# A change to a kernel

A Trainium2 kernel in raw Bass. Each change is traced through the code before it is run; then its result is given, and at the end why.

## The inputs

From the reference program:

~~~python
D_MODEL = 1024
BATCH = 1
SEQ = 1024
DEPTH = 1
CHUNK = 128
A_WIDTH = D_MODEL
A_GROUPS = 8
A_GROUP_DIM = A_WIDTH // A_GROUPS
N_HEADS = 16
HEAD_DIM = 64
B_WIDTH = N_HEADS * HEAD_DIM
DILATED_PATTERNS = ((128, 1), (512, 4), (2048, 16))
BLOCK = 128
N_BRANCHES = 2
EPS = 1e-6
NEG_INF = -1e30
IN_COLS = 3 * A_WIDTH + 4 * B_WIDTH + N_BRANCHES * D_MODEL
DEPTH_2 = 2
N_A = DEPTH_2 // 2
N_B = DEPTH_2 - N_A
EXPAND = 2
D_INNER = EXPAND * D_MODEL
SSM_HEAD_DIM = 64
SSM_HEADS = D_INNER // SSM_HEAD_DIM
N_GROUPS = 4
HEADS_PER_GROUP = SSM_HEADS // N_GROUPS
D_STATE = 128
CONV_K = 4
CONV_DIM = D_INNER + 2 * N_GROUPS * D_STATE
IN_PROJ_DIM = 2 * D_INNER + 2 * N_GROUPS * D_STATE + SSM_HEADS
DT_MIN = 0.001
DT_MAX = 0.1
SB_HEAD_DIM = 64
SB_HEADS = D_MODEL // SB_HEAD_DIM
SB_WIDTH = SB_HEADS * SB_HEAD_DIM
SB_BLOCK = 128
PLE_DIM = 256
NORM_EPS = 1e-6
_drawn_inputs = setup_inputs
def setup_inputs(seed=0):
    out = dict(first_inputs(seed))
    for name, value in second_inputs(seed + 1).items():
        if name != "x":
            out[name + "_2"] = value
    return out
def setup_inputs(seed=0):
    import zlib
    import numpy as np
    out = dict(_drawn_inputs(seed))
    spreads = {}
    factors = {'g_v': 6.271,
     'm_conv_b_2': 5.911,
     'kv_norm_2': 4.08,
     'k_norm_2': 8.0,
     's_norm_2': 4.242,
     'q_norm_2': 8.0,
     'ple_norm_2': 5.928}
    for name, (base, spread) in spreads.items():
        noise = np.random.default_rng([zlib.crc32(name.encode()), seed]).standard_normal(out[name].shape)
        drawn = base * np.exp(spread * noise) if base else spread * noise
        out[name] = __import__('jax').numpy.asarray(drawn.astype(out[name].dtype))
    for name, factor in factors.items():
        out[name] = (out[name] * factor).astype(out[name].dtype)
    return out
~~~

## The kernel

This version passes the check below. Parts that the changes do not touch are left out, as marked.

~~~python
from contextlib import ExitStack
import numpy as np
import concourse.bass as bass
from concourse import mybir
F32 = mybir.dt.float32
F32R = mybir.dt.float32r
ALU = mybir.AluOpType
ACT = mybir.ActivationFunctionType
P = 128
S = 1024
DM = 1024
KT = DM // P
NC = S // P
H = 512
EPS = 1e-6
HEADS = 16
HD = 64
PAIRS = HEADS // 2
NEG = -1e30
GROUPS = 4
GT = 4
# ... lines 22 to 38 left out
class Kernel:
    def __init__(self, nc, ctx, io):
        self.nc, self.io = nc, io
        self.taken = []
        def sb(name, shape, dt=F32):
            return ctx.enter_context(nc.sbuf_tensor(name, shape, dt))
        self.ones = sb("ones", [P, P])
        self.ident = sb("ident", [P, P])
# ... lines 47 to 54 left out
        self.whi = sb("whi", [P, 2, 8, P], F32R)
        self.wlo = sb("wlo", [P, 2, 8, P], F32R)
        self.w_land = [ctx.enter_context(nc.semaphore(f"w_land{s}")) for s in range(2)]
        self.w_hi = ctx.enter_context(nc.semaphore("w_hi"))
        self.w_lo = ctx.enter_context(nc.semaphore("w_lo"))
    def semaphores(self, prefix):
        def sem(name):
            self.taken.append(self.nc.alloc_semaphore(prefix + name))
# ... lines 63 to 68 left out
    def gain(self, name, k):
        return self.vec[:, VEC[name] + k:VEC[name] + k + 1]
# ... lines 71 to 76 left out
        n0, count = FIRST[stage], STAGES[stage]
# ... lines 78 to 82 left out
    def split_hi(self, act, lap, s):
        act.wait_ge(self.w_land[s], 16 * lap + 16)
        act.activation(self.whi[:, s, :, :], self.wraw[:, s, :, :], ACT.Copy).then_inc(self.w_hi, 1)
    def split_lo(self, dve, lap, s):
        dve.wait_ge(self.w_hi, 2 * lap + (s + 1))
        dve.tensor_tensor(self.wlo[:, s, :, :], self.wraw[:, s, :, :],
                          self.whi[:, s, :, :].bitcast(F32), ALU.subtract).then_inc(self.w_lo, 1)
    def products(self, pe, out, s, w0, k, xhi, xlo, half, start, stop):
        cols = slice(half * H, half * H + H)
        pe.matmul(out, self.whi[:, s, w0, :], xhi[:, k, cols], start=start, stop=False)
        pe.matmul(out, self.whi[:, s, w0, :], xlo[:, k, cols], start=False, stop=False)
        return pe.matmul(out, self.wlo[:, s, w0, :], xhi[:, k, cols], start=False, stop=stop)
    def dense(self, pe, out, s, xhi, xlo, x_ready=None):
        for k in range(KT):
            if x_ready is not None:
                pe.wait_ge(x_ready, k + 1)
# ... lines 99 to 104 stand in the diff
            act.activation(xhi[:, k, :], src[:, k, :], ACT.Copy).then_inc(done, 1)
        else:
            act.activation(xhi[:, k, :], src[:, k, :], ACT.Copy, scale=self.gain(gain, k)).then_inc(done, 1)
    def tile_lo(self, dve, xlo, xhi, src, k, gain, hi_done, done):
        dve.wait_ge(hi_done, k + 1)
        high = xhi[:, k, :].bitcast(F32)
        if gain is None:
            dve.tensor_tensor(xlo[:, k, :], src[:, k, :], high, ALU.subtract).then_inc(done, 1)
        else:
            dve.scalar_tensor_tensor(xlo[:, k, :], src[:, k, :], self.gain(gain, k), high,
                                     ALU.mult, ALU.subtract).then_inc(done, 1)
# ... lines 116 to 165 left out
def stage_v(K, block, D, x_sb, xhi, xlo, vN):
    nc, n0 = K.nc, FIRST["v"]
    with ExitStack() as ctx:
        sem = K.semaphores("v_")
        turned = ctx.enter_context(nc.psum_tensor("v_turned", [P, S], F32))
        sums = ctx.enter_context(nc.psum_tensor("v_sums", [P, H], F32))
        scaled = ctx.enter_context(nc.sbuf_tensor("v_scaled", [P, 2, S], F32))
        x_hi, x_lo, sq_done, acc_done = sem("x_hi"), sem("x_lo"), sem("sq"), sem("acc")
        sums_done, root_done, rtok_done = sem("sums"), sem("root"), sem("rtok")
        spread_done, r_done = sem("spread"), sem("r")
        mm, evac, gelu, vsq, vacc = sem("mm"), sem("evac"), sem("gelu"), sem("vsq"), sem("vacc")
# ... lines 177 to 197 left out
        def _(pe):
            pe.wait_ge(const_land, 48)
            def input_tile(s, k):
                pe.wait_ge(x_lo, k + 1)
# ... lines 202 to 232 left out
            def tile(n, s):
                pe.wait_ge(K.w_lo, n + (n0 + 1))
                pe.wait_ge(evac, n - 1)
                K.dense(pe, D[:, s, :], s, xhi, xlo).then_inc(mm, 1)
# ... lines 237 to 329 left out
def stage_ug(K, block, before, D, xhi, xlo, vN, yhi, ylo):
    nc, io, n0 = K.nc, K.io, FIRST["ug"]
    ends, steps = before
    with ExitStack() as ctx:
# ... lines 334 to 341 left out
        mm, u_scaled, g_scaled, u_gelu, g_silu = sem("mm"), sem("us"), sem("gs"), sem("gelu"), sem("silu")
        ws_land, bs_land, select_go = sem("ws_land"), sem("bs_land"), sem("select_go")
        wm_done, v_scaled, mix, biased, uy, y_done = sem("wm"), sem("vs"), sem("mix"), sem("biased"), sem("uy"), sem("y")
        y_hi, y_lo = sem("y_hi"), sem("y_lo")
# ... lines 346 to 441 left out
    nc, n0 = K.nc, FIRST["pa"]
# ... lines 443 to 445 left out
        mm, g_scaled, g_sig, m_done, spilled = sem("mm"), sem("gs"), sem("sig"), sem("merged"), sem("spilled")
# ... lines 447 to 502 left out
        return dict(mm=mm, g_scaled=g_scaled, spilled=spilled)
# ... lines 504 to 517 left out
def half_done_slot(c, half):
    return SLOT_OF[(2 * c + half) * KT + KT - 1]
def stage_attention(K, block, before, D, xhi, xlo, stack, out, y_first, gates):
    nc, io = K.nc, K.io
    name = "att"
    n0 = FIRST[name]
    TK, TQ, TV, TG = range(4)
    with ExitStack() as ctx:
        sem = K.semaphores(name + "_")
        sb = lambda n, shape: ctx.enter_context(nc.sbuf_tensor(f"{name}_{n}", shape, F32))
# ... lines 528 to 547 left out
        dn, evac = sem("dn"), sem("evac")
# ... lines 549 to 586 left out
        def _(pool):
# ... lines 588 to 606 left out
            def split(p, c):
                K.split_lo(pool, 2 * p + (n0 // 2 + c // 2), c % 2)
# ... lines 609 to 637 left out
            pool.wait_ge(y_left, 16 * PAIRS)
        @block.tensor
        def _(pe):
            def units(p, a, b):
                for u in range(a, b):
# ... lines 643 to 649 left out
                    if k == KT - 1:
                        last.then_inc(dn, 1)
# ... lines 652 to 727 left out
        def _(act):
            def split(p, c):
                if not (isinstance(p, int) and p == 0 and c < 2):
                    act.wait_ge(dn, 8 * p + (2 * c - 2))
                K.split_hi(act, 2 * p + (n0 // 2 + c // 2), c % 2)
# ... lines 733 to 768 left out
            def pair(p, q, more):
                for slot in range(19):
# ... lines 771 to 780 left out
                    if slot == half_done_slot(0, 1) + 1:
                        split(p + 1, 2)
                    if slot == half_done_slot(1, 1) + 1:
                        split(p + 1, 3)
                    if more:
                        if slot == half_done_slot(TK, 1) + 1:
# ... lines 787 to 789 left out
                    if slot == half_done_slot(2, 1) + 1:
                        split(p + 2, 0)
# ... lines 792 to 796 left out
            split(0, 2)
            high(0, 0, TK)
            split(0, 3)
            high(0, 0, TQ)
            split(1, 0)
            for g in range(2):
# ... lines 803 to 808 stand in the diff
                cols = slice(half * H, half * H + H)
                dve.wait_ge(dn, 8 * p + (2 * c + half + 1))
                if c == TK and not (p == 0):
                    dve.wait_ge(k_lo, 2 * p)
# ... lines 813 to 815 left out
                if c == TQ and p < PAIRS:
# ... lines 817 to 820 left out
            def low_q(p, q, h):
                dve.wait_ge(q_hi, p + 1)
                rows_h = slice(HD * h, HD * h + HD)
                dve.tensor_tensor(stack[HD - HD * h:P - HD * h, q, h, :], qT[rows_h, :],
                                  stack[rows_h, q, h, :].bitcast(F32), ALU.subtract).then_inc(q_lo, 1)
# ... lines 826 to 843 left out
            def low_v(p, q, g):
# ... lines 845 to 848 left out
                dve.tensor_tensor(v1[:, q, 4 * g:4 * g + 4, 0:HD], v[:, :, HD:P],
                                  v1[:, q, 4 * g:4 * g + 4, HD:P].bitcast(F32), ALU.subtract).then_inc(v_lo, 1)
            def low_weights(p, u, g):
# ... lines 852 to 854 left out
                dve.tensor_tensor(w_low[:, n % 2, 0:cols], turned[n % 2][:, 0:cols],
                                  w_high[:, n % 2, 0:cols].bitcast(F32), ALU.subtract).then_inc(t_lo, 1)
# ... lines 857 to 895 left out
                if c == TQ:
                    for h in range(2):
                        low_q(0, 0, h)
            for g in range(2):
# ... lines 900 to 905 stand in the diff
    HALF = KT // 2
    with ExitStack() as ctx:
        sem = K.semaphores("pb_")
        D2, D3, D4 = (ctx.enter_context(nc.psum_tensor(f"pb_D{i}", [P, S], F32)) for i in (2, 3, 4))
        late = [t[:, :] for t in (D, D2, D3, D4)]
# ... lines 911 to 913 left out
        y_hi, y_lo, y_land = sem("y_hi"), sem("y_lo"), [sem(f"y_land{k}") for k in range(HALF)]
        mm, g_scaled, g_sig, prod, m_done, a_land = sem("mm"), sem("gs"), sem("sig"), sem("prod"), sem("merged"), sem("a_land")
# ... lines 916 to 933 left out
        def _(pe):
            def gate_tile(i):
                if i == 0:
                    pe.sem_inc(mm, 1)
                else:
                    pe.wait_ge(K.w_lo, 2 * i + (n0 + 1))
                    pe.wait_ge(g_scaled, i)
                    K.dense(pe, D[:, :], 0, xhi, xlo).then_inc(mm, 1)
            def early_tile(i):
# ... lines 943 to 949 stand in the diff
                    pe.wait_ge(g_scaled, HALF)
                if i == HALF + 1:
                    pe.wait_ge(prod, HALF)
                K.dense(pe, late[i - HALF], i % 2, yhi, ylo).then_inc(mm, 1)
# ... lines 954 to 959 left out
        def _(act):
            def early_tile(i):
                act.wait_ge(g_scaled, i + 1)
                act.activation(gate, gate, ACT.Sigmoid).then_inc(g_sig, 1)
                for s in range(2):
                    act.wait_ge(mm, 2 * i + s + 1)
                    K.split_hi(act, i + (n0 // 2 + 1), s)
            def late_tile(i):
                act.wait_ge(g_land[i % 2], 16 * ((i - HALF) // 2) + 16)
                act.activation(loaded_gate[i % 2], loaded_gate[i % 2], ACT.Sigmoid).then_inc(g_sig, 1)
                act.wait_ge(mm, HALF + i + 1)
                K.split_hi(act, n0 // 2 + HALF + (i - HALF) // 2 + 1, i % 2)
                for n in MERGED_PARTS[i]:
# ... lines 973 to 979 stand in the diff
                K.tile_hi(act, yhi, y, k, None, y_hi)
            for i in range(HALF):
                early_tile(i)
            for i in range(HALF, KT):
                late_tile(i)
        @block.vector
        def _(dve):
# ... lines 987 to 992 left out
            def early_tile(i):
# ... lines 994 to 996 left out
                K.split_lo(dve, i + (n0 // 2 + 1), 0)
                dve.wait_ge(mm, 2 * i + 2)
                merge_tile(i, gate, D2[:, :])
                K.split_lo(dve, i + (n0 // 2 + 1), 1)
            def late_tile(i):
                dve.wait_ge(mm, HALF + i + 1)
                merge_tile(i, loaded_gate[i % 2], late[i - HALF])
                K.split_lo(dve, n0 // 2 + HALF + (i - HALF) // 2 + 1, i % 2)
                for n in MERGED_PARTS[i]:
                    dve.wait_ge(o_hi, n + 1)
                    k = (HALF + n) % KT
# ... lines 1008 to 1014 stand in the diff
                early_tile(i)
            for i in range(HALF, KT):
                late_tile(i)
        return dict(mm=mm, prod=prod, o_lo=o_lo)
SH = 32
GH = SH // GROUPS
# ... lines 1021 to 1027 left out
class Decay:
    def __init__(self, nc, ctx, parts):
        sb = lambda n, shape, dt=F32: ctx.enter_context(nc.sbuf_tensor("decay_" + n, shape, dt))
        self.hi, self.lo, self.gain = parts
        self.tri, self.head, self.expA = sb("tri", [P, P]), sb("head", [P, 2, SH]), sb("expA", [P, SH])
def stage_out(K, block, before, f_sb, xhi, xlo, x_dram, decay):
    nc, io, n0, name = K.nc, K.io, FIRST["out"], "out"
    with ExitStack() as ctx:
        sem = K.semaphores(name + "_")
        D = ctx.enter_context(nc.psum_tensor(name + "_D", [P, 2, S], F32))
        raw = ctx.enter_context(nc.sbuf_tensor("decay_raw", [P, KT, SH], F32))
        mm, added = sem("mm"), sem("added")
        order = [(KT // 2 + i) % KT for i in range(KT)]
        sq_done, acc_done, landed, w_done = sem("sq"), sem("acc"), sem("landed"), sem("w_done")
# ... lines 1042 to 1050 left out
        def _(sp):
            sp.wait_ge(before["mm"], 3 * KT // 2)
            sp.dma_start(raw[:, :, :], io["w_dt"][:, :, :]).then_inc(landed, 16)
            sp.dma_start(decay.head[:, :, :], io["dt_head"][:, :].partition_broadcast(P)).then_inc(landed, 16)
            sp.dma_start(decay.tri[:, :], io["causal"][:, :]).then_inc(landed, 16)
# ... lines 1056 to 1068 left out
        def _(pe):
            for n in range(KT):
# ... lines 1071 to 1082 left out
                elif n < KT - 1:
                    K.dense(pe, D[:, n % 2, :], n % 2, xhi, xlo).then_inc(mm, 1)
# ... lines 1085 to 1089 left out
        def _(act):
            act.wait_ge(landed, 48)
            act.activation(decay.hi[:, :, :], raw[:, :, :], ACT.Copy).then_inc(w_done, 1)
            act.activation(decay.expA[:, :], decay.head[:, 1, :], ACT.Exp)
            for n in range(KT - 1):
# ... lines 1095 to 1097 left out
                for i in range(2):
                    if n >= 2:
                        act.wait_ge(acc_done, 2 * n + i - 3)
                    act.activation(K.sq[:, i, :] if n else accs[i][:, :], f_sb[:, n, :], ACT.Square,
                                   scale=K.gain("g_final", n) if i else 1.0).then_inc(sq_done, 1)
# ... lines 1103 to 1111 left out
def stage_ssm(K, block, before, xhi, xlo, f_sb, decay, dt, dte, acum, e_acum, e_end, acum_dram):
    nc, io, n0 = K.nc, K.io, FIRST["ssm"]
    out_mm, out_added, out_acc, x_free, add_tile = before
    with ExitStack() as ctx:
        sem = K.semaphores("ssm_")
        sb = lambda n, shape, dt=F32: ctx.enter_context(nc.sbuf_tensor("ssm_" + n, shape, dt))
        D = ctx.enter_context(nc.psum_tensor("ssm_D", [P, S], F32))
# ... lines 1119 to 1131 left out
        yhi = sb("yhi", [P, GT, S], F32R)
# ... lines 1133 to 1141 left out
        ylo = sb("ylo", [P, GT, S], F32R)
# ... lines 1143 to 1149 left out
        dn, evac = sem("dn"), sem("evac")
# ... lines 1151 to 1156 left out
        silu, yz, y_hi, y_lo = sem("silu"), sem("yz"), sem("y_hi"), sem("y_lo")
# ... lines 1158 to 1161 left out
        x_hi, x_lo, dt_mm, copied, stored = sem("x_hi"), sem("x_lo"), sem("dt_mm"), sem("copied"), sem("stored")
# ... lines 1163 to 1202 left out
        def _(pe):
# ... lines 1204 to 1283 left out
            def group(g):
# ... lines 1285 to 1330 left out
                for o in (3, 2, 0, 1):
# ... lines 1332 to 1335 left out
                    for k in range(GT - 1):
                        if o == 3:
                            pe.wait_ge(y_lo, 4 * g + (k + 1))
# ... lines 1339 to 1341 left out
                pe.wait_ge(y_lo, 4 * g + 4)
                for o in range(4):
                    out_products(o, GT - 1).then_inc(dn, 1)
                K.norm_spread(pe, pY, rtok_done, g + 1, spread_done)
                pe.wait_ge(st_done, STEPS * g + STEPS)
                for o in range(4, 2 * KT):
# ... lines 1348 to 1353 left out
                    last.then_inc(dn, 1)
# ... lines 1355 to 1357 left out
        def _(act):
            def split(g, m, outs):
                act.wait_ge(dn, OUTS * g + outs)
                K.split_hi(act, 7 * g + (n0 // 2 + m // 2), m % 2)
            def start():
                for k in range(KT):
# ... lines 1364 to 1369 left out
                    act.activation(xhi[:, k, :], f_sb[:, k, :], ACT.Copy, scale=decay.gain[:, k:k + 1]).then_inc(x_hi, 1)
                for i in range(2):
                    act.wait_ge(out_acc, 2 * (KT - 2) - 1 + i)
                    act.activation(K.sq[:, i, :], f_sb[:, KT - 1, :], ACT.Square,
                                   scale=K.gain("g_final", KT - 1) if i else 1.0).then_inc(sq_base, 1)
# ... lines 1375 to 1399 left out
            def group(g):
# ... lines 1401 to 1438 left out
                def high_y(k, cols):
                    act.sem_inc(high_go, 1)
                    return act.activation(yhi[:, k, cols], xs[:, k, cols], ACT.Copy,
# ... lines 1442 to 1446 left out
                for k in range(GT - 1):
                    act.wait_ge(yz_early, 3 * g + (k + 1))
                    high_y(k, slice(0, Y_EARLY)).then_inc(y_hi_early, 1)
                for k in range(GT - 1):
                    act.wait_ge(yz, 4 * g + (k + 1))
                    high_y(k, slice(Y_EARLY, S)).then_inc(y_hi, 1)
# ... lines 1453 to 1455 left out
                act.wait_ge(yz, 4 * g + GT)
                high_y(GT - 1, slice(0, S)).then_inc(y_hi, 1)
                square_y(2)
                square_y(GT - 1)
# ... lines 1460 to 1466 stand in the diff
            for g in range(GROUPS):
                group(g)
        @block.vector
        def _(dve):
            def split(g, m):
                K.split_lo(dve, 7 * g + (n0 // 2 + m // 2), m % 2)
            def scale(g, o, dst, half):
                cols = slice(half * H, half * H + H)
                dve.wait_ge(dn, OUTS * g + (o + 1))
# ... lines 1476 to 1481 left out
            def start():
                for k in range(KT):
                    if k == KT - 1:
                        add_tile(dve, k)
                    dve.wait_ge(x_hi, k + 1)
                    dve.scalar_tensor_tensor(xlo[:, k, :], f_sb[:, k, :], decay.gain[:, k:k + 1],
                                             xhi[:, k, :].bitcast(F32), ALU.mult, ALU.subtract).then_inc(x_lo, 1)
# ... lines 1489 to 1583 left out
            def group(g):
# ... lines 1585 to 1611 left out
                for slot in range(10):
# ... lines 1613 to 1623 left out
                    if slot == 7:
                        dve.wait_ge(y_turned, 8 * g + 7)
                        for k in range(GT - 1):
                            gate_y(k, slice(0, Y_EARLY)).then_inc(yz_early, 1)
# ... lines 1628 to 1638 left out
                for k in range(GT - 1):
                    dve.wait_ge(y_hi, 4 * g + (k + 1))
                    low_y(k, late).then_inc(y_lo, 1)
# ... lines 1642 to 1644 left out
                gate_y(GT - 1, slice(0, S)).then_inc(yz, 1)
                split(g, 11)
                dve.wait_ge(y_hi, 4 * g + GT)
                low_y(GT - 1, slice(0, S)).then_inc(y_lo, 1)
# ... lines 1649 to 1660 left out
                for j in range(KT):
                    for half in range(2):
                        cols = slice(half * H, half * H + H)
                        dve.wait_ge(dn, OUTS * g + (20 + 2 * j + half + 1))
                        dve.tensor_tensor(tmp[:, cols], banks[2 * j + half], Rg[:, cols],
# ... lines 1666 to 1672 stand in the diff
            for q in (xd, y_done, y_turned):
                dve.sem_inc(q, 1)
            start()
            for g in range(GROUPS):
                group(g)
        @block.gpsimd
        def _(pool):
            def group(g):
                for c in range(STEPS):
# ... lines 1682 to 1686 left out
                    for b in ([0, 1] if c == 0 else [c + 1] if c + 1 < NC else []):
                        pool.wait_ge(row_land[b % 2], 64 * g + (16 * (b // 2) + 16))
                        pool.sem_inc(select_go, 1)
                        pool.affine_select(out=E[b % 2], in_=E[b % 2], compare_op=ALU.is_ge, fill=NEG, base=0,
# ... lines 1691 to 1696 stand in the diff
                q_parts=16, q_square=16, q_sum=17)
def stage_embed(K, block, xhi, xlo, f_sb, unused):
    nc, io, name = K.nc, K.io, "ple0"
    n0 = FIRST[name]
    KP = 2
    with ExitStack() as ctx:
        sem = K.semaphores(name + "_")
        sb = lambda n, shape, dt=F32: ctx.enter_context(nc.sbuf_tensor(f"{name}_{n}", shape, dt))
        D = ctx.enter_context(nc.psum_tensor(name + "_D", [P, 2, S], F32))
        pP = ctx.enter_context(nc.psum_tensor(name + "_pP", [P, 2, S], F32))
        p_raw, p_hi, p_lo = unused[:, 0:KP, :], sb("p_hi", [P, KP, S], F32R), sb("p_lo", [P, KP, S], F32R)
        w_raw = unused[:, KP:2 * KP, :].rearrange("p a (b m) -> p (a b) m", m=P)
        w_raw = w_raw.rearrange("p (j k) m -> p j k m", k=KP)
        w_hi, w_lo = sb("w_hi", [P, KT, KP, P], F32R), sb("w_lo", [P, KT, KP, P], F32R)
# ... lines 1711 to 1713 left out
        landed, parts, p_lows = sem("landed"), sem("parts"), sem("p_lows")
        mm, pm, scaled, sig, gated, added = sem("mm"), sem("pm"), sem("scaled"), sem("sig"), sem("gated"), sem("added")
        x_hi, x_lo, sq_done, acc_done = sem("x_hi"), sem("x_lo"), sem("sq"), sem("acc")
# ... lines 1717 to 1746 left out
        def _(sp):
            sp.dma_start(p_raw[:, :, :], io["pT"][0].rearrange("(k p) t -> p k t", p=P)).then_inc(landed, 16)
            sp.dma_start(w_raw[:, :, :, :], io["w_ple"][0].rearrange("j p k m -> p j k m")).then_inc(landed, 16)
            K.load_ahead(sp, name)
        @block.tensor
        def _(pe):
            def embed(j):
                s = j % 2
                if j >= 2:
                    pe.wait_ge(gated, j - 1)
                for k in range(KP):
                    for half in range(2):
                        cols = slice(half * H, half * H + H)
                        pe.matmul(pP[:, s, cols], w_hi[:, j, k, :], p_hi[:, k, cols], start=k == 0, stop=False)
                        pe.matmul(pP[:, s, cols], w_hi[:, j, k, :], p_lo[:, k, cols], start=False, stop=False)
                        last = pe.matmul(pP[:, s, cols], w_lo[:, j, k, :], p_hi[:, k, cols],
                                         start=False, stop=k == KP - 1)
                last.then_inc(pm, 1)
            for j in range(KT):
                s = j % 2
                if j == KT - 1:
                    embed(j)
# ... lines 1769 to 1784 stand in the diff
                    last = K.products(pe, D[:, 1, half * H:half * H + H], 1, k, k, xhi, xlo, half, k == 0, k == KT - 1)
                last.then_inc(x_free if k < KT - 1 else mm, 1)
        @block.scalar
# ... lines 1788 to 1802 stand in the diff
        @block.gpsimd
        def _(pool):
            for n in range(1, KT - 2):
                sum_square(pool, n)
        @block.vector
# ... lines 1808 to 1823 stand in the diff
        steps = dict(sigmoid=sigmoid, square=square, sum_square=sum_square, scale=scale, weigh=weigh)
        return ends, steps
def stage_stick(K, block, before, xhi, xlo, f_sb, f_dram, stack, out, embed):
    nc, io = K.nc, K.io
    name = "stick"
    ends, steps = before
    n0 = FIRST[name]
    TK, TV, TQ, TG = range(4)
    with ExitStack() as ctx:
        sem = K.semaphores(name + "_")
        sb = lambda n, shape: ctx.enter_context(nc.sbuf_tensor(f"{name}_{n}", shape, F32))
        ps = lambda n, cols: ctx.enter_context(nc.psum_tensor(f"{name}_{n}", [P, cols], F32))
        D = ps("D", S)
# ... lines 1837 to 1850 left out
        keep = sb("keep", [P, 2, S + 1])
# ... lines 1852 to 1855 left out
        gains = sb("gains", [P, 1])
        select = sb("select", [P, 2])
        first = sb("first", [P, S])
        kT = K.sq[:, 0, :]
        kRaw, square, kN = K.sq[:, 0, :], K.sq[:, 1, :], K.sq[:, 1, :]
        dn, evac = sem("dn"), sem("evac")
# ... lines 1862 to 1866 left out
        landed, masks, w_gain, recip = sem("landed"), sem("masks"), sem("w_gain"), sem("recip")
        turn, t_hi, t_lo, pv = sem("turn"), sem("t_hi"), sem("t_lo"), sem("pv")
        y_part, y_add, y_out, silu, gated = sem("y_part"), sem("y_add"), sem("y_out"), sem("silu"), sem("gated")
        x_hi, x_lo, sums_done, root_done = sem("x_hi"), sem("x_lo"), sem("sums"), sem("root")
# ... lines 1871 to 1881 left out
        def _(sp):
            sp.wait_ge(ends["added"], KT)
            sp.dma_start(select[:, :], io["select"][:, :]).then_inc(landed, 16)
# ... lines 1885 to 1895 left out
            sp.wait_ge(qk, 16 * (PAIRS - 1))
# ... lines 1897 to 1903 left out
            for j in range(KT):
                sp.wait_ge(e_copy, 2 * j + 2)
                sp.dma_start(embed[j, :, :], K.sq[:, j % 2, :]).then_inc(e_left[j % 2], 16)
                if j == KT - 3:
                    sp.wait_ge(qk, 16 * PAIRS)
# ... lines 1909 to 1913 left out
        def output_parts(act, k):
            if k < KT - 1:
                act.wait_ge(y_land[k], 16)
            else:
                act.wait_ge(y_out, PAIRS)
            if k == KT // 2:
                act.wait_ge(e_mm, 2 * KT)
            src = f_sb[:, k, :] if k < KT - 1 else y_sb[:, :]
            act.activation(xhi[:, k, :], src, ACT.Copy).then_inc(o_hi, 1)
        def output_low_parts(dve, k):
            src = f_sb[:, k, :] if k < KT - 1 else y_sb[:, :]
            dve.wait_ge(o_hi, k + 1)
            dve.tensor_tensor(xlo[:, k, :], src, xhi[:, k, :].bitcast(F32), ALU.subtract).then_inc(o_lo, 1)
        @block.tensor
        def _(pe):
            def units(p, a, b):
                for u in range(a, b):
# ... lines 1931 to 1937 left out
                    if k == KT - 1:
                        last.then_inc(dn, 1)
            def first_units(half, k0, k1):
                for k in range(k0, k1):
                    pe.wait_ge(x_lo, k + 1)
                    last = K.products(pe, D[:, half * H:half * H + H], 0, k, k, xhi, xlo, half, k == 0, k == KT - 1)
                if k1 == KT:
                    last.then_inc(dn, 1)
# ... lines 1946 to 2023 left out
            def embed_half(n):
                j, half = n // 2, n % 2
                if n == 0:
                    pe.wait_ge(e_low, 2)
                    pe.wait_ge(evac, 8 * PAIRS + 2)
# ... lines 2029 to 2072 left out
            pe.wait_ge(masks, 4)
# ... lines 2074 to 2077 left out
        def _(act):
            def split(p, c):
                if not (isinstance(p, int) and p == 0 and c < 2):
                    act.wait_ge(dn, 8 * p + (2 * c - 2))
                if not (isinstance(p, int) and p == PAIRS):
                    act.wait_ge(w_gain, 4 * p + (c + 1))
                K.split_hi(act, 2 * p + (n0 // 2 + c // 2), c % 2)
# ... lines 2085 to 2163 left out
            def ahead(p, q, slot):
                if slot == half_done_slot(0, 1) + 1:
                    split(p, 2)
                if slot == half_done_slot(1, 1) + 1:
                    split(p, 3)
                if slot == AUX_SLOT["q_sum"]:
                    square_of(p, q, 1)
                    split(p + 1, 0)
                aux(p, q, slot)
            def pair(p, q, more):
                for slot in range(19):
# ... lines 2175 to 2180 left out
                    if slot == 1:
                        gate(p, q)
                        split(p + 1, 1)
                    if not more:
                        if slot in (2, 3):
                            act.wait_ge(e_land, 32)
                            act.wait_ge(dn, 8 * PAIRS)
# ... lines 2188 to 2200 stand in the diff
                        output_parts(act, k)
            act.sem_inc(sig, 1)
            act.wait_ge(ends["mm"], KT - 1)
            split(0, 0)
            for k in range(KT - 1):
                act.wait_ge(ends["x_free"], k + 1)
                K.tile_hi(act, xhi, f_sb, k, None, x_hi)
            steps["sigmoid"](act, KT - 1)
            act.wait_ge(ends["mm"], KT)
            split(0, 1)
            steps["square"](act, KT - 1)
            K.tile_hi(act, xhi, f_sb, KT - 1, None, x_hi)
            K.norm_root(act, pV, DM, sums_done, root_done)
            act.wait_ge(masks, 4)
# ... lines 2215 to 2217 left out
            for p in range(PAIRS):
                pair(p, p % 2, p < PAIRS - 1)
        @block.vector
        def _(dve):
            def split(p, c):
                K.split_lo(dve, 2 * p + (n0 // 2 + c // 2), c % 2)
            def scale(p, q, c, half):
                cols = slice(half * H, half * H + H)
                dve.wait_ge(dn, 8 * p + (2 * c + half + 1))
# ... lines 2227 to 2233 left out
            def products(p, r):
# ... lines 2235 to 2238 left out
                dve.tensor_tensor_scan(k, k, first[:, S - n:S][:, ::-1], 0.0, ALU.mult, ALU.max).then_inc(scan, 1)
            def low_v(p, q, g):
# ... lines 2241 to 2244 left out
                dve.tensor_tensor(v1[:, q, 4 * g:4 * g + 4, 0:HD], v[:, :, HD:P],
                                  v1[:, q, 4 * g:4 * g + 4, HD:P].bitcast(F32), ALU.subtract).then_inc(v_lo, 1)
            def low_weights(p, u, g):
# ... lines 2248 to 2250 left out
                dve.tensor_tensor(w_low[:, n % 2, 0:cols], turned[n % 2][:, 0:cols],
                                  w_high[:, n % 2, 0:cols].bitcast(F32), ALU.subtract).then_inc(t_lo, 1)
# ... lines 2253 to 2264 left out
            def norm_k(p, g):
                dve.wait_ge(k_spread, 2 * p + (g + 1))
                k = kRaw[:, g * H:g * H + H]
                dve.scalar_tensor_tensor(k, k, gains[:, 0:1], pV[:, :], ALU.mult, ALU.mult).then_inc(k_done, 1)
# ... lines 2269 to 2274 left out
            def low_q(p, q, h):
                dve.wait_ge(q_hi, p + 1)
                rows_h = slice(HD * h, HD * h + HD)
                dve.tensor_tensor(stack[HD - HD * h:P - HD * h, q, h, :], qT[rows_h, :],
                                  stack[rows_h, q, h, :].bitcast(F32), ALU.subtract).then_inc(q_lo, 1)
# ... lines 2280 to 2293 left out
            def ahead(p, q, slot):
# ... lines 2295 to 2298 left out
                if slot == 2 and p > 0:
                    split(p, 1)
                if slot == half_done_slot(0, 1) + 1:
                    split(p, 2)
                if slot == half_done_slot(1, 1) + 1:
                    split(p, 3)
                aux(p, q, slot)
            def pair(p, q, more):
                for slot in range(19):
# ... lines 2308 to 2313 left out
                    if not more and slot == 2:
                        split(p + 1, 1)
                    if not more and slot in (3, 4):
                        dve.wait_ge(e_high, slot - 2)
                        dve.tensor_tensor(e_lo[slot - 3], e_raw[slot - 3], e_hi[slot - 3].bitcast(F32),
# ... lines 2319 to 2329 stand in the diff
                        output_low_parts(dve, k)
            dve.sem_inc(evac, 2)
            dve.sem_inc(t_lo, 2)
            dve.sem_inc(y_add, 1)
            split(0, 0)
            for k in range(KT - 2):
                K.tile_lo(dve, xlo, xhi, f_sb, k, None, x_hi, x_lo)
            steps["scale"](dve, KT - 1)
            K.tile_lo(dve, xlo, xhi, f_sb, KT - 2, None, x_hi, x_lo)
            steps["weigh"](dve, KT - 1)
            split(0, 1)
            steps["sum_square"](dve, KT - 1)
# ... lines 2342 to 2354 stand in the diff
        @block.gpsimd
        def _(pool):
            def gain(p, c):
                n = (p + (n0 // 4)) * 2 + c // 2
                pool.wait_ge(K.w_land[c % 2], 16 * n + 16)
                g = K.vec[:, VEC["kv_norm"]:VEC["kv_norm"] + KT] if c in (TK, TV) else \
                    K.vec[:, VEC["s_norm"]:VEC["s_norm"] + KT]
                tile = K.wraw[:, c % 2, :, :]
                pool.tensor_tensor(tile, tile, g.unsqueeze(2).to_broadcast([P, KT, P]), ALU.mult).then_inc(w_gain, 1)
            def weigh(p, r):
# ... lines 2365 to 2369 left out
                pool.tensor_tensor(row, row,
                                   keep[:, r % 2, S - n + 1:S + 1], ALU.mult).then_inc(ex, 1)
# ... lines 2372 to 2377 left out
            def low_k(p, q):
# ... lines 2379 to 2381 left out
                for h in range(2):
                    rows_h = slice(HD * h, HD * h + HD)
                    pool.tensor_tensor(k_low[rows_h, h, :], kT[rows_h, :],
                                       stack[rows_h, q, 2 + h, :].bitcast(F32), ALU.subtract).then_inc(k_lo, 1)
# ... lines 2386 to 2423 left out
            pool.wait_ge(masks, 4)
# ... lines 2425 to 2449 left out
def stage_sout(K, block, before, xhi, xlo, h, f_dram):
    nc, n0 = K.nc, FIRST["sout"]
    with ExitStack() as ctx:
        sem = K.semaphores("sout_")
        D = ctx.enter_context(nc.psum_tensor("sout_D", [P, 2, S], F32))
        mm, added, sq_done, acc_done, x_free = sem("mm"), sem("added"), sem("sq"), sem("acc"), sem("x_free")
# ... lines 2456 to 2483 left out
        def _(pe):
            pe.wait_ge(before["e_copy"], 2 * KT)
            for n in range(KT):
                pe.wait_ge(K.w_lo, n0 + n + 1)
                if n == 1:
                    pe.wait_ge(before["sig"], 16 * PAIRS + 1)
                if n >= 2:
                    pe.wait_ge(added, n - 1)
                if n < KT - 1:
                    K.dense(pe, D[:, n % 2, :], n % 2, xhi, xlo, before["o_lo"] if n == 0 else None).then_inc(mm, 1)
# ... lines 2494 to 2515 left out
def stage_last(K, block, before, xhi, xlo, h, product, embed, out):
    nc, io, name = K.nc, K.io, "ple1"
    n0 = FIRST[name]
    ends, steps = before
    with ExitStack() as ctx:
        sem = K.semaphores(name + "_")
        D = ctx.enter_context(nc.psum_tensor(name + "_D", [P, 2, S], F32))
        spread = ctx.enter_context(nc.psum_tensor(name + "_spread", [P, S], F32))
        sums = ctx.enter_context(nc.psum_tensor(name + "_sums", [P, H], F32))
        gate = K.sq
        mm, scaled, sig, gated, added = sem("mm"), sem("scaled"), sem("sig"), sem("gated"), sem("added")
        x_hi, x_lo, sums_done, root_done = sem("x_hi"), sem("x_lo"), sem("sums"), sem("root")
# ... lines 2528 to 2531 left out
        def _(sp):
            for q in ends["e_left"]:
                sp.wait_ge(q, 16 * (KT // 2))
            for j in range(KT):
                sp.dma_start(product[:, j, :], embed[j, :, :]).then_inc(e_land[j], 16)
# ... lines 2537 to 2601 left out
def bass_program(nc, io, out):
    with ExitStack() as ctx:
        K = Kernel(nc, ctx, io)
        def tensors(stack, *names, dt=F32):
            return [stack.enter_context(nc.sbuf_tensor(n, [P, KT, S], dt)) for n in names]
# ... lines 2607 to 2609 left out
        embed = nc.dram_tensor("embed", (KT, P, S), F32, kind="Internal").ap()
# ... lines 2611 to 2614 left out
        with ExitStack() as b1:
# ... lines 2616 to 2618 left out
            with ExitStack() as b2:
# ... lines 2620 to 2622 left out
                with nc.Block() as block:
                    with nc.psum_tensor("a_D", [P, 2, S], F32) as D:
# ... lines 2625 to 2627 left out
                        with ExitStack() as b3:
                            yhi, ylo = tensors(b3, "ya_hi", "ya_lo", dt=F32R)
# ... lines 2630 to 2634 left out
                with nc.Block() as block, ExitStack() as b3:
                    with bank, ExitStack() as b4:
                        yhi, ylo = tensors(b4, "yb_hi", "yb_lo", dt=F32R)
                        before = stage_pb(K, block, D, xhi, xlo, y_dram, y, yhi, ylo, branch_a, gates, y)
                    with ExitStack() as shared:
                        parts = [shared.enter_context(nc.sbuf_tensor("decay_" + n, [P, KT, SH], F32R)) for n in ("hi", "lo")]
                        parts.append(shared.enter_context(nc.sbuf_tensor("decay_gain", [P, KT], F32)))
# ... lines 2642 to 2648 left out
                with nc.Block() as block:
                    with nc.sbuf_tensor("ple_in", [P, 4, S], F32) as unused:
# ... lines 2651 to 2693 left out
    put("q_g", np.tile(a["q_norm_2"][0], 2))
    put("k_g", np.tile(a["k_norm_2"], 2))
# ... lines 2696 to 2714 left out
~~~

## The check

Each version is built for the chip and then run in the instruction-level simulator with its race detector on. The run must end, and the outputs must be finite and agree with the reference within bounds. A version can fail by a data race, a semaphore race, a deadlock, NaN or inf, wrong values, a read of memory that it has not written, or a refusal by the build. The simulator fills memory that was never written with NaN and refuses most reads of bytes that still belong to an earlier tile.

## Change 1, to the kernel above

~~~diff
--- before.py
+++ after.py
@@ -99,6 +99,18 @@
             for half in range(2):
                 last = self.products(pe, out[:, half * H:half * H + H], s, k, k, xhi, xlo, half,
                                      k == 0, k == KT - 1)
+        return last
+    def dense_by_parts(self, pe, out, s, xhi, xlo, hi_ready, lo_ready):
+        for k in range(KT):
+            pe.wait_ge(hi_ready, k + 1)
+            for half in range(2):
+                cols = slice(half * H, half * H + H)
+                pe.matmul(out[:, cols], self.whi[:, s, k, :], xhi[:, k, cols], start=k == 0, stop=False)
+                pe.matmul(out[:, cols], self.wlo[:, s, k, :], xhi[:, k, cols], start=False, stop=False)
+            pe.wait_ge(lo_ready, k + 1)
+            for half in range(2):
+                cols = slice(half * H, half * H + H)
+                last = pe.matmul(out[:, cols], self.whi[:, s, k, :], xlo[:, k, cols], start=False, stop=k == KT - 1)
         return last
     def tile_hi(self, act, xhi, src, k, gain, done):
         if gain is None:
@@ -803,6 +815,7 @@
                 high_v(0, 0, g)
             for p in range(PAIRS):
                 pair(p, p % 2, p < PAIRS - 1)
+            split(PAIRS + 1, 1)
         @block.vector
         def _(dve):
             def scale(p, q, c, half):
@@ -900,6 +913,7 @@
                 low_v(0, 0, g)
             for p in range(PAIRS):
                 pair(p, p % 2, p < PAIRS - 1)
+            K.split_lo(dve, 2 * (PAIRS + 1) + n0 // 2, 1)
 MERGED_PARTS = {4: (0, 1, 2), 5: (3, 4), 6: (5,), 7: (6, 7)}
 def stage_pb(K, block, D, xhi, xlo, y_dram, y, yhi, ylo, spill, gates, merged):
     nc, n0 = K.nc, FIRST["pb"] + 4
@@ -943,7 +957,10 @@
                 pe.wait_ge(K.w_lo, 2 * i + (n0 + 2))
                 if i >= 1:
                     pe.wait_ge(prod, i)
-                K.dense(pe, D2[:, :], 1, yhi, ylo, y_lo if i == 0 else None).then_inc(mm, 1)
+                if i == 0:
+                    K.dense_by_parts(pe, D2[:, :], 1, yhi, ylo, y_hi, y_lo).then_inc(mm, 1)
+                else:
+                    K.dense(pe, D2[:, :], 1, yhi, ylo).then_inc(mm, 1)
             def late_tile(i):
                 pe.wait_ge(K.w_lo, n0 + HALF + i + 1)
                 if i == HALF:
@@ -973,7 +990,6 @@
                     act.wait_ge(m_done, n + 2)
                     k = (HALF + n) % KT
                     act.activation(xhi[:, k, :], merged[:, k, :], ACT.Copy).then_inc(o_hi, 1)
-            K.split_hi(act, n0 // 2, 1)
             for k in range(KT):
                 if k >= HALF:
                     act.wait_ge(y_land[k - HALF], 16)
@@ -1008,7 +1024,6 @@
                     dve.tensor_tensor(xlo[:, k, :], merged[:, k, :], xhi[:, k, :].bitcast(F32),
                                       ALU.subtract).then_inc(o_lo, 1)
             dve.sem_inc(m_done, 1)
-            K.split_lo(dve, n0 // 2, 1)
             for k in range(KT):
                 K.tile_lo(dve, ylo, yhi, y, k, None, y_hi, y_lo)
             for i in range(HALF):
@@ -1460,7 +1475,7 @@
                 act.wait_ge(sums_done, g + 1)
                 act.activation(K.root[:, :], pCB[:, 0:NC], ACT.Sqrt, scale=1.0 / GC,
                                bias=K.eps[:, 0:1]).then_inc(root_done, 1)
-                for m in range(4):
+                for m in range(4 if g < GROUPS - 1 else 3):
                     split(g, 12 + m, 24 + 4 * m)
             act.sem_inc(cb_copy, 1)
             start()
@@ -1666,7 +1681,7 @@
                                           ALU.mult).then_inc(evac, 1)
                         dve.wait_ge(evac, OUTS * g + (20 + 2 * j + half + 3))
                         dve.tensor_tensor(f_sb[:, j, cols], f_sb[:, j, cols], tmp[:, cols], ALU.add).then_inc(scaled, 1)
-                    if j % 2 == 1:
+                    if j % 2 == 1 and not (g == GROUPS - 1 and j == KT - 1):
                         split(g, 12 + j // 2)
                     dve.wait_ge(scaled, 16 * g + (2 * j + 2))
             dve.sem_inc(evac, 2)
@@ -1691,6 +1706,7 @@
                                            pattern=[[0, GH], [1, P]], channel_multiplier=-1).then_inc(sel, 1)
             for g in range(GROUPS):
                 group(g)
+PARTS_SLOT = 11
 EMBED_HALVES = {4: (0,), 5: (1,), 6: (2,), 7: (3,), 8: (4,), 9: (5,), 10: (6,), 11: (7,), 12: (8,), 13: (9,),
             14: (10,), 15: (11,), 16: (12,), 17: (13,), 18: (14, 15)}
 AUX_SLOT = dict(k_square=5, k_sum=6, k_wide=8, k_spread0=9, k_spread1=10, v_turn0=12, v_turn1=13, k_parts=11, k_low=17,
@@ -1769,16 +1785,18 @@
                 pe.wait_ge(K.w_lo, n0 + j + 1)
                 if j >= 2:
                     pe.wait_ge(scaled, j - 1)
-                if j < KT - 1:
-                    K.dense(pe, D[:, s, :], s, xhi, xlo, x_lo if j == 0 else None).then_inc(mm, 1)
                 if j == 0:
-                    pe.wait_ge(p_lows, 2)
+                    K.dense_by_parts(pe, D[:, s, :], s, xhi, xlo, x_hi, x_lo).then_inc(mm, 1)
+                elif j < KT - 1:
+                    K.dense(pe, D[:, s, :], s, xhi, xlo).then_inc(mm, 1)
                 if j == 1:
                     pe.wait_ge(acc_done, KT)
                     K.norm_sums(pe, sums, sums_done)
+                    pe.wait_ge(p_lows, 2)
+                    embed(0)
                     K.norm_spread(pe, spread, rtok_done, 1, spread_done)
                     pe.wait_ge(r_done, 1)
-                if j < KT - 1:
+                if 0 < j < KT - 1:
                     embed(j)
             for k in range(KT):
                 for half in range(2):
@@ -1788,15 +1806,18 @@
         def _(act):
             for k in range(KT):
                 K.tile_hi(act, xhi, f_sb, k, name, x_hi)
+            K.split_hi(act, n0 // 2, 1)
             act.wait_ge(landed, 32)
             act.activation(p_hi[:, :, :], p_raw[:, :, :], ACT.Copy).then_inc(parts, 1)
             act.activation(w_hi[:, :, :, :], w_raw[:, :, :, :], ACT.Copy).then_inc(parts, 1)
             for k in range(KT):
                 K.square(act, f_sb[:, k, :], k, sq_done, acc_done)
+            act.wait_ge(mm, 1)
+            K.split_hi(act, n0 // 2 + 1, 0)
             K.norm_root(act, sums, DM, sums_done, root_done)
             for n in range(KT - 1):
                 sigmoid(act, n)
-                if n < KT - 2:
+                if 0 < n < KT - 2:
                     act.wait_ge(mm, n + 1)
                     K.split_hi(act, n // 2 + (n0 // 2 + 1), n % 2)
                 square(act, n)
@@ -1808,16 +1829,19 @@
         def _(dve):
             for k in range(KT):
                 K.tile_lo(dve, xlo, xhi, f_sb, k, name, x_hi, x_lo)
+            K.split_lo(dve, n0 // 2, 1)
+            dve.wait_ge(parts, 1)
+            dve.tensor_tensor(p_lo[:, :, :], p_raw[:, :, :], p_hi[:, :, :].bitcast(F32), ALU.subtract).then_inc(p_lows, 1)
             dve.wait_ge(parts, 2)
-            dve.tensor_tensor(p_lo[:, :, :], p_raw[:, :, :], p_hi[:, :, :].bitcast(F32), ALU.subtract).then_inc(p_lows, 1)
             dve.tensor_tensor(w_lo[:, :, :, :], w_raw[:, :, :, :], w_hi[:, :, :, :].bitcast(F32),
                               ALU.subtract).then_inc(p_lows, 1)
             K.sum_squares(dve, KT, sq_done, acc_done)
+            K.split_lo(dve, n0 // 2 + 1, 0)
             K.norm_recip(dve, root_done, rtok_done)
             K.norm_copy(dve, spread, spread_done, r_done)
             for n in range(KT - 1):
                 scale(dve, n)
-                if n < KT - 2:
+                if 0 < n < KT - 2:
                     K.split_lo(dve, n // 2 + (n0 // 2 + 1), n % 2)
                 weigh(dve, n)
         ends = dict(mm=mm, pm=pm, scaled=scaled, gated=gated, added=added, acc=new_acc, x_free=x_free)
@@ -2188,13 +2212,13 @@
                             act.activation(e_hi[slot - 2], e_raw[slot - 2], ACT.Copy).then_inc(e_high, 1)
                         for n in EMBED_HALVES.get(slot - 1, ()):
                             embed_copy(n)
+                        if PARTS_SLOT <= slot < PARTS_SLOT + KT // 2:
+                            output_parts(act, slot - PARTS_SLOT)
                     if more:
                         ahead(p + 1, 1 - q, slot)
                 if not more:
                     for n in EMBED_HALVES[18]:
                         embed_copy(n)
-                    for k in range(KT // 2):
-                        output_parts(act, k)
                 part_y(p, 7)
                 if not more:
                     for k in range(KT // 2, KT):
@@ -2319,11 +2343,10 @@
                                           ALU.subtract).then_inc(e_low, 1)
                     if more:
                         ahead(p + 1, 1 - q, slot)
+                    elif PARTS_SLOT < slot <= PARTS_SLOT + KT // 2:
+                        output_low_parts(dve, slot - PARTS_SLOT - 1)
                 if more:
                     scale(p + 1, 1 - q, 3, 1)
-                else:
-                    for k in range(KT // 2):
-                        output_low_parts(dve, k)
                 add_y(p, 7)
                 if not more:
                     for k in range(KT // 2, KT):
@@ -2342,13 +2365,14 @@
             K.tile_lo(dve, xlo, xhi, f_sb, KT - 1, None, x_hi, x_lo)
             K.norm_recip(dve, root_done, rtok_done)
             K.norm_copy(dve, scores, spread_done, r_done)
-            dve.wait_ge(landed, 16)
-            dve.memset(first[:, 0:S - P], 0.0).then_inc(masks, 1)
-            dve.tensor_copy(first[:, S - P:S], K.ident[:, :]).then_inc(masks, 1)
-            dve.memset(keep[:, :, S:S + 1], 0.0).then_inc(masks, 1)
-            dve.tensor_tensor(gains[:, :], K.gain("q_g", 0), K.gain("k_g", 0), ALU.mult).then_inc(masks, 1)
             for slot in range(19):
                 ahead(0, 0, slot)
+                if slot == half_done_slot(0, 0) + 1:
+                    dve.wait_ge(landed, 16)
+                    dve.memset(first[:, 0:S - P], 0.0).then_inc(masks, 1)
+                    dve.tensor_copy(first[:, S - P:S], K.ident[:, :]).then_inc(masks, 1)
+                    dve.memset(keep[:, :, S:S + 1], 0.0).then_inc(masks, 1)
+                    dve.tensor_tensor(gains[:, :], K.gain("q_g", 0), K.gain("k_g", 0), ALU.mult).then_inc(masks, 1)
             scale(0, 0, 3, 1)
             for p in range(PAIRS):
                 pair(p, p % 2, p < PAIRS - 1)
~~~

### Trace

1. Hunks in order.
 - `dense_by_parts` is new. It waits on `hi_ready` and `lo_ready`, reads `whi`, `wlo`, `xhi` and `xlo`, and writes a two-bank PSUM output.
 - Attention ACT gains `split(PAIRS + 1, 1)`, and DVE gains the matching `K.split_lo`. These touch slot 1 of `whi`/`wlo`, and `w_hi`, `w_lo`, `dn`.
 - pb: early tile 0 goes by parts, and the slot 1 splits leave ACT and DVE.
 - ssm: in group 3 the split m=15 is dropped on both engines.
 - `PARTS_SLOT = 11`.
 - ple0: slot 1 splits are added. Tile 0 goes by parts, `embed(0)` moves to j=1, the tile 2 split moves before the norm, and `p_lo` waits for `parts` 1.
 - stick: four output parts move into slots 11-14 (ACT) and 12-15 (DVE), and the mask writes move inside the first `ahead` loop.

2. `dense_by_parts` arithmetic. At k=0, each half issues whi·xhi with start, then wlo·xhi and whi·xlo without. k=7 ends with `stop=k == KT - 1`. The terms equal those of `products`. Each half is 512 fp32, one bank, and has one start, so no second start clears an open group. All operands are F32R in SBUF. `tile_hi` and `tile_lo` each increment once per k, so waits 1..8 match. PE waits on `K.w_lo` before the call, which covers `wlo` and, through `w_hi`, `whi`. The returned last matmul is the last issued, and the Trainium skill's TensorE page has matmuls completing in program order, so `mm` is sound.

3. Attention split index. `split(9, 1)` gives lap 18 + n0/2, slot 1. pb's removed call used n0pb//2. pb's gate tile 0 is already made (`pe.sem_inc(mm, 1)`), and attention prints `split(p + 2, 0)`, which for p=7 is split(9,0), tile n0+36. That sets n0pb = n0+36, so the removed tile n0pb+1 = n0+37 is what is now split. pb waits `w_lo` n0pb+2 at early tile 0: the same total.

4. Is slot 1 free then? ACT waits `dn >= 8*9 + 0 = 72`. Tile (8,3) is the last user of slot 1 and gives increments 71 and 72. The `p < PAIRS` guard in `scale` shows that p=8 occurs. Units of p=8 therefore reach 72, and whi[1] and wlo[1] are free.

5. Is tile n0+37 landed inside this block? The attention SP queue is left out. Were its load issued only in pb's block, ACT would stall at `w_land[1]`. Two raw slots allow the load once tile 35 has been split. The deciding line is unseen.

6. Two engines now increment `w_lo` in one block: Pool through `K.split_lo(pool, ...)` for tile 36, DVE for tile 37. Can DVE's come first? DVE waits `w_hi` for tile 37, which follows ACT's tile 36 high part, not Pool's low part. If PE's wait of n0+37 for gate tile 0 were met by DVE's increment, it would read an unfinished wlo[0]. An order exists if PE passes that wait before the last products which DVE's final `add_y` needs. Those PE and Pool lines are left out. This stays the largest open point: ACT issues tile 36's high part at slot 15 of pair 7, DVE's new split is its very last instruction, so such an order is plausible but not printed.

7. pb after removal. `early_tile(0)` splits lap n0//2+1 next, in sequence. ACT's yhi and DVE's ylo loops remain, and PE waits on both per k. No circle: `y_hi` needs `y_land` from DMA, and `y_lo` needs only `y_hi`.

8. ssm. m=15 has lap 7*3+n0/2+7 = n0/2+28, slot 1, which is ple0's tile 1. ACT now runs m=0..2 (12, 13, 14), and DVE skips only j=7. Both sides drop the same one. ple0 adds `K.split_hi(act, n0 // 2, 1)` and the low part. The dropped `dn` wait guarded slot 1 reuse; a new Block is opened for ple0, after ssm's PE work.

9. ple0 waits. ACT: 8 `tile_hi`, split tile 1, parts, squares, `mm` 1, split tile 2. PE tile 0 needs x_hi, x_lo and w_lo n0+1, none of which lies behind ACT's `mm` wait. PE j=1 needs w_lo n0+2 (DVE, after tile_lo), then acc_done 8, then sums, then p_lows 2. DVE order: low parts, split 1, p_lows, squares, split 2 (needs ACT after `mm` 1), norm_recip. No cycle. Tile 2 reuses slot 0 after `mm` 1. The loop skips n=0, and n=1 takes tile 3 slot 1 after `mm` 2, so laps stay sequential.

10. `embed(0)` between sums and spread. D and pP take all 8 banks, so `sums` and `spread` must alias some. Formerly embed(0) wrote pP[:,0] before both norms and had to survive until it was read. Hence neither lies in pP[:,0], and the move cannot overwrite them. ACT reading `sums` meanwhile is in another bank. `0 < j` keeps one embed(0), and the pm order 0,1,2 holds.

11. `p_lo` needs only p_hi: `parts` 1 is exactly the first activation. Good.

12. Stick output parts. Slot 11 writes xhi[:,0]. Projection reads of xhi end at `dn` 8*PAIRS, awaited by ACT at slots 2 and 3. Embed operands evidently sit in the upper half, since `if k == KT // 2: act.wait_ge(e_mm, 2 * KT)` guards k>=4 only; k=0..3 needed no such wait. DVE at slot 12 waits o_hi 1, given at ACT slot 11, and so on to slot 15 with o_hi 4; ACT never waits on o_lo.

13. `y_land[0..3]`: are those loads queued before SP's `e_copy` loop? If they followed `qk 16*PAIRS` at j=5, which needs e_copy 12 from slot 16, ACT would hang at slot 11. The issuing lines are left out; room exists before the loop, after `qk` 112.

14. Masks. PE, ACT and Pool wait `masks` 4. DVE now first runs `ahead` up to half_done_slot(0,0)+1. The scale there needs `dn` 1, from `first_units`, whose own waits are for x_lo only. `split(0,2)` comes at half_done_slot(0,1)+1, later, after the masks. `gains`, `first` and `keep` serve norm_k, the scan and the Pool weights, k work starting at slot 5. That closes, provided `first_units` stands before PE's wait, as its x_lo pacing suggests.

15. Weighing. Flags, laps and counts match everywhere. The riskiest new access is DVE's wlo[1] write with its `w_lo` increment beside Pool's; its `w_hi` wait guards the data, while the order against Pool's increment rests on unseen lines. Next is a hang over y_land or tile 37's load. Nothing printed fails for certain, so a pass is forecast, with a semaphore race as the main alternative.

Verdict before the run: it passes the check (chance of passing: 67 in 100).

### Result

The version failed with a semaphore race.

~~~text
SemaphoreRace: DVE (I-9126) increments semaphore 103:w_lo from 77 to 78 and is not ordered after PE (I-6153)'s wait for it >= 77, which can be met by Pool (I-1876) (incremented it to 77) and also by this update: on hardware the wait may pass after either.
~~~

## Trying a fix

Step 6 found this. Pool's I-1876 makes 77 for tile 76; DVE's I-9126 is the added `K.split_lo`, making 78 for tile 77, unordered against PE's wait for 77. A repair must order 78 behind 77. Pool's own queue does so.

~~~diff
--- before.py
+++ after.py
@@ -648,4 +648,5 @@
                 output(p, p % 2)
                 store(p)
+            split(PAIRS + 1, 1)
             pool.wait_ge(y_left, 16 * PAIRS)
         @block.tensor
@@ -914,5 +915,4 @@
             for p in range(PAIRS):
                 pair(p, p % 2, p < PAIRS - 1)
-            K.split_lo(dve, 2 * (PAIRS + 1) + n0 // 2, 1)
 MERGED_PARTS = {4: (0, 1, 2), 5: (3, 4), 6: (5,), 7: (6, 7)}
 def stage_pb(K, block, D, xhi, xlo, y_dram, y, yhi, ylo, spill, gates, merged):
~~~

Pool now makes both increments in program order, so the step to 78 follows the one that PE's wait for 77 counts. The lap and slot stay the same, and the total is still 78 when pb starts. Pool waits for ACT's last high part, which needs nothing behind that point of Pool's queue in the printed code. The load of tile 77 and the order of the stick block's `y_land` loads and moved masks remain unseen, and a second fault may show there. Chance of passing: 77 in 100.

The patched version passed the check.

The run confirms that with both increments made by Pool no race is reported and the loads and masks left open hold; the patched version was not run on a chip. The patch cures the fault: 78 now follows the increment that PE counts. It gives up DVE as the maker of this low part, which still stays in the attention block. A DVE wait for `w_lo` 77 before its split would be another place, untried. The sentence before the run that a repair must order 78 behind 77 was too strict: ordering it after PE's wait for 77 would serve as well.

## Why change 1 failed

The rule is the message's: a wait that two unordered increments can meet is a race. An increment beyond the awaited count is safe when it follows the wait, or follows the increments that the wait counted. The added split waits for `w_hi` only, which follows ACT's high part and neither of these. Before the change DVE made this part in pb's block, after attention's wait.

A chip could be harmed (not run): PE could read `wlo` slot 0 before Pool finished it and compute wrong gates. The message itself says that on hardware the wait may pass after either.

The trace in hindsight. Step 6 found the place and the right number, "PE's wait of n0+37", and even the damage, an unfinished `wlo[0]`. It then called an ordering through the final `add_y` "plausible" because the split is DVE's last instruction. Being last on DVE orders nothing against PE unless DVE waits for something PE does after its `w_lo` wait, or for Pool's increment.

Step 4 had already computed a useful figure: ACT's gate is `dn` 72, the end of the tile before. If the gate tile counts on in `dn`, which the left-out PE lines decide, its first half gives 73, and neither ACT's gate nor the wait inside `split_lo` asks for it. So these two waits give no order; that no other wait of DVE gives one rests on the message, because those lines are left out.

Step 15 named this increment as the riskiest access and a semaphore race as the main alternative, yet its forecast of a pass was wrong. The `w_hi` wait does guard the slot 1 data that it speaks of; the data at risk is slot 0, which Pool writes and PE reads on the strength of the count.

The hangs suspected in steps 5 and 13 are no faults: the patched version has the same loads and output parts, and it ran to its end.

To carry over. When a change adds or moves an increment of a counting semaphore so that another engine's increments are no longer ordered with it, check each wait for a lower count that it could meet: the increment must be ordered after the wait, or after the increments that the wait counts. A matching total, or a guard on the mover's own slot, does not show that.
